# A change to a kernel

A Trainium2 kernel in raw Bass. Each change is traced through the code before it is run; then its result is given, and at the end why.

## The inputs

From the reference program:

~~~python
D_MODEL = 1024
BATCH = 1
SEQ = 512
DEPTH = 2
GRID_W = 64
CTX_LEN = 256
EPS = 1e-6
A_HEADS = 4
A_QK_DIM = 64
A_V_DIM = 2 * A_QK_DIM
B_HEADS = 8
B_HEAD_DIM = 64
A_Q_W = A_HEADS * 2 * A_QK_DIM
A_V_W = A_HEADS * A_V_DIM
B_W = B_HEADS * B_HEAD_DIM
ATTN_SPLITS = [A_Q_W, 2 * A_Q_W, 2 * A_Q_W + A_V_W, 2 * A_Q_W + A_V_W + B_W, 2 * A_Q_W + A_V_W + 2 * B_W]
ATTN_IN_W = 2 * A_Q_W + A_V_W + 3 * B_W
ATTN_OUT_W = A_V_W + B_W
Q_BLOCK = 128
NA_ROWS = 8
NA_COLS = 16
ROPE_BASE = 10000.0
CHUNK = 128
C_GROUPS = 8
C_WIDTH = D_MODEL
C_GROUP_W = C_WIDTH // C_GROUPS
PEER_HEADS = 8
N_KEYS = 128
N_EXPERTS = N_KEYS * N_KEYS
PEER_KEY_DIM = 256
PEER_HALF = PEER_KEY_DIM // 2
PEER_TOPK = 16
PEER_BLOCK = 128
N_ATTN_LAYERS = (DEPTH + 1) // 2
N_CHUNK_LAYERS = DEPTH // 2
kernel_name = "hybrid_diffattn_natten_chunkgmlp_peer_prefix"
_drawn_inputs = setup_inputs
def setup_inputs(seed: int = 0) -> dict:
    key = jax.random.key(seed)
    ks = jax.random.split(key, 26)
    D = D_MODEL
    La, Lc = N_ATTN_LAYERS, N_CHUNK_LAYERS
    def nrm(k, shape, s):
        return jax.random.normal(k, shape, jnp.float32) * s
    return {
        "x": nrm(ks[0], (BATCH, SEQ, D), 1.0),
        "c": nrm(ks[1], (BATCH, D), 1.0),
        "ctx": nrm(ks[2], (BATCH, CTX_LEN, D), 1.0),
        "c_ctx": nrm(ks[3], (D,), 1.0),
        "w_mod": nrm(ks[4], (DEPTH, D, 6 * D), D ** -0.5),
        "b_mod": nrm(ks[5], (DEPTH, 6 * D), 0.02),
        "attn_w_in": nrm(ks[6], (La, D, ATTN_IN_W), D ** -0.5),
        "attn_w_out": nrm(ks[7], (La, ATTN_OUT_W, D), ATTN_OUT_W ** -0.5),
        "lambda_q1": nrm(ks[8], (La, A_QK_DIM), 0.1),
        "lambda_k1": nrm(ks[9], (La, A_QK_DIM), 0.1),
        "lambda_q2": nrm(ks[10], (La, A_QK_DIM), 0.1),
        "lambda_k2": nrm(ks[11], (La, A_QK_DIM), 0.1),
        "subln_g": 1.0 + nrm(ks[12], (La, A_V_DIM), 0.05),
        "na_rpb": nrm(ks[13], (La, B_HEADS, 2 * NA_ROWS - 1, 2 * NA_COLS - 1), 0.5),
        "chunk_w_in": nrm(ks[14], (Lc, D, 2 * C_WIDTH), D ** -0.5),
        "chunk_b_in": nrm(ks[15], (Lc, 2 * C_WIDTH), 0.02),
        "chunk_ln_g": 1.0 + nrm(ks[16], (Lc, C_WIDTH), 0.05),
        "chunk_ln_b": nrm(ks[17], (Lc, C_WIDTH), 0.02),
        "chunk_w_s": nrm(ks[18], (Lc, C_GROUPS, CHUNK, CHUNK), CHUNK ** -0.5),
        "chunk_b_s": 1.0 + nrm(ks[19], (Lc, C_GROUPS, CHUNK), 0.05),
        "chunk_w_out": nrm(ks[20], (Lc, C_WIDTH, D), C_WIDTH ** -0.5),
        "peer_w_query": nrm(ks[21], (DEPTH, D, PEER_HEADS * PEER_KEY_DIM), D ** -0.5),
        "peer_sub_keys": nrm(ks[22], (DEPTH, PEER_HEADS, 2, N_KEYS, PEER_HALF), PEER_HALF ** -0.5),
        "peer_u": nrm(ks[23], (DEPTH, N_EXPERTS, D), D ** -0.5),
        "peer_v": nrm(ks[24], (DEPTH, N_EXPERTS, D), PEER_HEADS ** -0.5),
        "final_norm_g": 1.0 + nrm(ks[25], (D,), 0.05),
    }
def setup_inputs(seed=0):
    import zlib
    import numpy as np
    out = dict(_drawn_inputs(seed))
    spreads = {}
    factors = {'lambda_k1': 5.891, 'lambda_q2': 6.397, 'chunk_b_in': 3.39, 'chunk_ln_b': 4.607}
    for name, (base, spread) in spreads.items():
        noise = np.random.default_rng([zlib.crc32(name.encode()), seed]).standard_normal(out[name].shape)
        drawn = base * np.exp(spread * noise) if base else spread * noise
        out[name] = jnp.asarray(drawn.astype(out[name].dtype))
    for name, factor in factors.items():
        out[name] = (out[name] * factor).astype(out[name].dtype)
    return out
~~~

## The kernel

This version passes the check below. Parts that the changes do not touch are left out, as marked.

~~~python
import math
from contextlib import ExitStack
import numpy as np
import concourse.bass as bass
from concourse import mybir
F32 = mybir.dt.float32
F32R = mybir.dt.float32r
U32 = mybir.dt.uint32
ACT = mybir.ActivationFunctionType
ALU = mybir.AluOpType
AX = mybir.AxisListType.X
P = 128
D = 1024
KT = D // P
T = 512
TT = T // P
TC = 256
TK = T + TC
KK = TK // P
CW = 512
NMOD = 6 * D // CW
GRID_W = 64
NA_ROWS, NA_COLS = 8, 16
HA, HB, DH = 4, 8, 64
QK_SCALE = DH ** -0.5
LAM_INIT = 0.8 - 0.6 * math.exp(-0.3 * 0)
EPS = 1e-6
PH, NKEY, TOPK = 8, 128, 16
HP = 2 * PH
NE = NKEY * NKEY
DEPTH = 2
NEG = -3.0e38
MASKED = -1.0e30
RING = 3
TOK = 8
NB = P // TOK
# ... lines 37 to 45 left out
NHI = NKEY // TOPK
# ... lines 47 to 53 left out
class Chain:
    def __init__(self, eng, sem, start=0):
        self.eng, self.sem, self.n = eng, sem, start
    def __call__(self, ins):
        self.n = self.n + 1
        ins.then_inc(self.sem, 1)
        self.eng.wait_ge(self.sem, self.n)
def backbone(nc, a, out):
    with ExitStack() as ctx:
        def sb(name, kib, shape, dt=F32):
            return nc.alloc_sbuf_tensor_at(name, shape, dt, offset=BASE + int(kib * 1024))
        def sem(name):
            return ctx.enter_context(nc.semaphore(name))
        hT = sb("hT", 0, [P, KT, T])
        mods = sb("mods", 16, [P, DEPTH, 6 * KT, 2])
        ones = sb("ones", 16.75, [P, P])
        ident = sb("ident", 17.25, [P, P])
        iota = sb("iota", 17.75, [P, P])
        cond = sb("cond", 18.25, [P, KT, 2])
        condS = sb("condS", 18.375, [P, KT, 2])
        bmod = sb("bmod", 18.5, [P, DEPTH, 6 * KT])
        fing = sb("fing", 19, [P, KT])
        rinv = sb("rinv", 20, [P, T])
        rms = rinv
        bu = sb("bu", 22, [P, KT])
        iota8 = sb("iota8", 22.75, [P, NHI])
        carrier = sb("carrier", 22.6875, [P, 1])
        iota16 = sb("iota16", 22.125, [P, TOPK])
        lamv = sb("lamv", 22.25, [P, 8])
        sublg = sb("sublg", 22.5, [P, 1])
        subg8 = sb("subg8", 22.53125, [P, 1])
        ones_row = sb("ones_row", 19.25, [1, P])
        lamtmp = sb("lamtmp", 104, [P, 2, DH])
        lamin = sb("lamin", 23, [P, 4, DH])
        xm = sb("xm", 24, [P, KT, T])
        sq = sb("sq", 108, [P, 2, T])
# ... lines 90 to 96 stand in the diff
        kaT = sb("kaT", 64, [P, HA, TK])
        qbT = sb("qbT", 76, [P, HB // 2, T])
        kbT = sb("kbT", 84, [P, HB // 2, TK])
        va = sb("va", 96, [P, KK, CW])
        vb = sb("vb", 108, [P, KK, CW])
        cosT = sb("cosT", 120, [P, T])
        sinT = sb("sinT", 122, [P, T])
        ropein = sb("ropein", 124, [P, 2, T])
        rot = sb("rot", 132, [P, P])
        mask = sb("mask", 132.5, [P, GRID_W])
# ... lines 107 to 178 left out
        ps = ctx.enter_context(nc.psum_tensor("ps", [P, 8, T], F32))
        def wide(pair):
            return ps[:, 2 * pair:2 * pair + 2, :].rearrange("p b n -> p (b n)")
        NIN, NOUT, NQ, NGI = 6, 2, 4, 4
# ... lines 183 to 185 left out
        W_IN = 0
# ... lines 187 to 191 left out
        NFIRST = 2 * D // CW
        NCH = DEPTH * NMOD
        slot_of, landed_by, before = [], [], []
        taken = [[] for _ in range(RING + 1)]
        for n, (kind, layer, c) in enumerate(chunks):
# ... lines 197 to 202 left out
        in_jobs = []
# ... lines 204 to 206 left out
        def columns(c, f, x):
            slot = slots[W_IN + c]
            return lambda k: (slot[:, k, f * P:(f + 1) * P], x[:, k, :])
        def tokens(c, x, tt):
            slot = slots[W_IN + c]
            return lambda k: (x[:, k, tt * P:(tt + 1) * P], slot[:, k, :])
        for c, (name, dst) in enumerate((("rope", qaT), ("rope", kaT), ("v", va), ("copy", qbT), ("copy", kbT),
                                         ("v", vb))):
            if name == "v":
                for tt in range(TT):
                    in_job("copy", c, CW, dst[:, tt, :], tokens(c, xm, tt))
                for tt in range(TC // P):
                    in_job("copy", c, CW, dst[:, TT + tt, :], tokens(c, xc, tt))
                continue
            for f in range(4):
                in_job(name, c, T, dst[:, f, 0:T], columns(c, f, xm))
            if c in (1, 4):
# ... lines 224 to 230 stand in the diff
        mod_read = sem("mod_read")
        macc_ready = sem("macc_ready")
        cond_ready = sem("cond_ready")
        mod_ready = sem("mod_ready")
        dve_step = sem("dve_step")
        lam_sum = sem("lam_sum")
        lam_exp = sem("lam_exp")
        lam_ready = sem("lam_ready")
        sq_ready = sem("sq_ready")
        sq_used = sem("sq_used")
        ms_ready = sem("ms_ready")
        rms_ready = sem("rms_ready")
# ... lines 243 to 246 left out
        rinv_ready = sem("rinv_ready")
        x_scaled = sem("x_scaled")
        x_ready = sem("x_ready")
# ... lines 250 to 310 left out
        v_gelu = sem("v_gelu")
        v_normed = sem("v_normed")
        u_mm = sem("u_mm")
        u_gelu = sem("u_gelu")
        sv_mm = sem("sv_mm")
# ... lines 316 to 324 stand in the diff
            for qt in range(TT):
                units.append(("diff", h, qt))
        for h in range(HB):
            for qt in range(TT):
                units.append(("near", h, qt))
        job_of = []
        njobs = 0
        for kind, h, qt in units:
            job_of.append(njobs)
# ... lines 334 to 341 stand in the diff
               (W_GIN + 2, u_mm, 4), (W_GIN + 3, u_mm, KT), (W_GOUT, h_mm, KT + 4), (W_GOUT + 1, h_mm, 2 * KT)]
        def mixhi_of(i):
            return mixhi[0 if i < 2 * KT else 1][i % 4]
        def mix_slot(i):
            return slot_of[MIX[i // KT][0]]
# ... lines 347 to 350 left out
        def query_tile(layer, n):
            return slot_of[W_Q[layer] + n // 4], slice(n % 4 * P, n % 4 * P + P)
        def pair_of(m):
            return m // 2 % 3, slice(m % 2 * P, m % 2 * P + P)
        def up_bank(m):
            return ps[:, m % 2, :]
        def hot_bank(half):
            return ps[:, 2 + half % 4, :]
# ... lines 359 to 365 left out
        def chunk_used(n):
            kind, layer, c = chunks[n]
            if kind == "attn_in":
                return proj_mm, sum(job[4] <= c for job in in_jobs)
            if kind == "attn_out":
                return h_mm, 4 * (c + 1)
            if kind == "gate_out":
                return h_mm, KT + 4 * (c + 1)
            if kind == "query":
                return q_mm, layer * HP + 4 * (c + 1)
            return (v_mm, TT * (c + 1)) if c < 2 else (u_mm, 4 * (c - 1))
        block = ctx.enter_context(nc.Block())
        @block.sync
# ... lines 379 to 384 stand in the diff
                kind, layer, c = chunks[n]
# ... lines 386 to 413 stand in the diff
                load_chunk(n)
            for h in range(HB):
                if h < 2:
                    sp.wait_ge(proj_mm, len(in_jobs))
                else:
                    sp.wait_ge(bias_used, h - 1)
                sp.dma_start(btab[:, h % 2, :, :], a["btab"][h]).then_inc(bias_in[h % 2], 16)
            load_chunk(W_Q0 + 2)
            sp.wait_ge(mix_used, 1)
            load_chunk(W_Q0 + 3)
            sp.dma_start(keysT[:, :, :], a["keysT"][0]).then_inc(keys_in, 16)
            load_chunk(W_Q0)
            load_chunk(W_Q0 + 1)
            def load_V(layer, m):
                if m >= 3:
                    sp.wait_ge(V_split, layer * NT + m - 2)
                elif m == 2:
# ... lines 431 to 451 left out
            def peer_loads(layer):
# ... lines 453 to 484 left out
                for m in range(NT):
# ... lines 486 to 491 left out
                    if layer == 0 and 16 <= m < 16 + RING:
                        load_chunk(W_GIN + m - 16)
                    if layer == 0 and m == 24:
                        for dst, name in ((lng, "ln_g"), (lnb, "ln_b"), (bsb, "b_s")):
                            sp.dma_start(dst[tuple(slice(None) for _ in dst.shape)],
# ... lines 497 to 502 left out
            for n in range(W_GIN + RING, len(chunks)):
                load_chunk(n)
            sp.wait_ge(h_mm, KT + 1)
            peer_loads(1)
            for k in range(KT):
                sp.wait_ge(x_scaled, 5 * KT + k + 1)
                sp.dma_start(out[k * P:(k + 1) * P, :], xm[:, k, :]).then_inc(stored, 16)
# ... lines 510 to 519 stand in the diff
                        added, count = ((h_added, n_mixer[0]), (dn_added, n_peer[0]),
# ... lines 521 to 533 stand in the diff
                    nc.scalar.activation(to[:, k, :], dst[:, k, :], ACT.Identity,
                                         bias=mods[:, layer, sh + k, who:who + 1]).then_inc(x_ready, 1)
            def split_mix(i0, i1):
                for i in range(i0, i1):
                    n = MIX[i // KT][0]
                    if i % KT == 0:
                        act_e.wait_ge(w_in[slot_of[n]], landed_by[n])
# ... lines 541 to 549 stand in the diff
                    nc.scalar.copy(dst, bank).then_inc(proj_out, 1)
                else:
                    at_least(act_e, rope_out, rope - 1)
                    nc.scalar.copy(ropein[:, rope % 2, :], bank).then_inc(rope_raw, 1)
            act_e.wait_ge(lam_sum, 1)
            nc.scalar.activation(lamv[:, 2:4], lamv[:, 0:2], ACT.Exp).then_inc(lam_exp, 1)
            def evac_probsT(u):
                act_e.wait_ge(probsT_mm, u + 1)
                at_least(act_e, av_mm, u - 1)
                nc.scalar.copy(ATbuf[:, u % 2, :], wide(2)[:, 0:TK]).then_inc(probsT_ready, 1)
            def finish(u):
                evac_probsT(u)
                kind, h, qt = units[u]
                if kind == "diff" and qt == TT - 1:
                    act_e.wait_ge(oms_ready, h + 1)
                    nc.scalar.activation(osq[:, :], osq[:, :], ACT.Sqrt).then_inc(orms_ready, 1)
            for u, (kind, h, qt) in enumerate(units):
                j = job_of[u]
                for m in range(2 if kind == "diff" else 1):
                    act_e.wait_ge(nmax_ready, j + m + 1)
                    first_over = [w for w in range(u) if job_of[w] <= j + m - 4]
                    if first_over:
                        act_e.wait_ge(probs_ready, first_over[-1] + 1)
                    src = wide((j + m) % 2)[:, 0:TK] if kind == "diff" else Sbuf[:, (j + m) % 2, :]
# ... lines 574 to 578 left out
            act_e.wait_ge(av_mm, HEAD_END)
# ... lines 580 to 582 left out
            act_e.wait_ge(o_normed, HA)
            act_e.wait_ge(o_out, len(units))
# ... lines 585 to 587 left out
            def split_query(layer, n):
                w = W_Q[layer] + n // 4
                slot, cols = query_tile(layer, n)
                if n % 4 == 0:
                    act_e.wait_ge(w_in[slot], landed_by[w])
                if n >= 3:
                    act_e.wait_ge(q_mm, layer * HP + n - 2)
# ... lines 595 to 598 left out
            def peer_route(layer):
                def scores_out(n):
                    i = layer * HP + n
                    act_e.wait_ge(score_done, i + 1)
                    nc.scalar.copy(S[:, n, :, :].rearrange("p r n -> p (r n)"), ps[:, 4 + n % 2, :]
                                   ).then_inc(S_ready, 1)
                def split_U(m):
                    slot, cols = pair_of(m)
                    act_e.wait_ge(U_in[slot], 16 * sum(w % 3 == slot for w in range(m // 2 + 1))
                                  + 16 * layer * sum(w % 3 == slot for w in range(NG)))
                    if m >= 3:
                        act_e.wait_ge(up_mm, layer * NT + m - 2)
                    else:
                        act_e.wait_ge(q_mm, layer * HP + HP + m - 2)
                    nc.scalar.copy(Uhi[(HP + m) % 3][:, :, :], Uraw[slot][:, :, cols]).then_inc(U_hi, 1)
                split_query(layer, 2)
                for n in range(HP):
                    i = layer * HP + n
                    act_e.wait_ge(q_mm, i + 1)
                    at_least(act_e, score_done, i - 1)
                    nc.scalar.copy(qT[n % 2][:, :], ps[:, 2 + n % 2, :]).then_inc(q_out, 1)
# ... lines 620 to 626 left out
                def gelu(m):
                    i = layer * NT + m
                    act_e.wait_ge(up_mm, i + 1)
                    at_least(act_e, act_stored[m % 2], 16 * (i // 2))
                    nc.scalar.activation(act_st[m % 2][:, :], up_bank(m), ACT.Gelu_apprx_tanh).then_inc(act_done, 1)
                def gates_out(b):
# ... lines 633 to 635 left out
                    for i in range(2):
                        half = (layer * TT * NB + b) * 2 + i
                        act_e.wait_ge(G_mm, half + 1)
                        t0 = b * TOK % CHT + 4 * i
                        nc.scalar.copy(G_st[c % 2][:, :, t0:t0 + 4].rearrange("p i t -> p t i"),
                                       hot_bank(half).rearrange("p (t i) -> p t i", t=4)).then_inc(G_out, 1)
                for m in range(NT):
# ... lines 643 to 645 left out
                    if m in EXP_AT:
                        r = EXP_AT[m]
                        act_e.wait_ge(gate_logits, layer * TT + r + 1)
# ... lines 649 to 655 left out
            def split_V(layer, m):
                act_e.wait_ge(V_in[m % 3], 16 * sum(w % 3 == m % 3 for w in range(m + 1))
                              + 16 * layer * sum(w % 3 == m % 3 for w in range(NT)))
                if m >= 3:
                    act_e.wait_ge(dn_mm, layer * (NT - 1) + m - 2)
# ... lines 661 to 664 left out
            def v_out(c):
                for tt in range(TT):
                    act_e.wait_ge(v_mm, c * TT + tt + 1)
                    nc.scalar.activation(vsb[:, tt, c * CW:(c + 1) * CW], ps[:, c * TT + tt, :],
                                         ACT.Gelu_apprx_tanh).then_inc(v_gelu, 1)
            def u_out(c):
                for f in range(4 * c, 4 * c + 4):
                    act_e.wait_ge(u_mm, f + 1)
                    nc.scalar.activation(uT[:, f, :], ps[:, f, :], ACT.Gelu_apprx_tanh,
                                         bias=bu[:, f:f + 1]).then_inc(u_gelu, 1)
# ... lines 675 to 683 left out
            act_e.wait_ge(var_ready, 1)
            nc.scalar.activation(rstd[:, 0, :], rstd[:, 0, :], ACT.Sqrt).then_inc(std_ready, 1)
# ... lines 686 to 690 left out
            for k in range(KT):
                act_e.wait_ge(y_ready, k + 1)
                nc.scalar.copy(yhi[:, k, :], yT[:, k, :]).then_inc(y_hi, 1)
            split_mix(6 * KT + 4, 8 * KT)
            norm(4, lambda: first_queries(1))
            peer_route(1)
            peer_dense(1)
            norm(5)
        @block.tensor
        def _(pe):
# ... lines 701 to 729 stand in the diff
                nc.tensor.matmul(ps[:, 4 + rope % 2, :], rot[:, :], ropein[:, rope % 2, :],
                                 start=True, stop=True).then_inc(rope_mm, 1)
            for j, (kind, bank, _, rope, c, operands) in enumerate(in_jobs):
                n = W_IN + c
                chunk_landed(n)
                if j >= 4:
                    before = in_jobs[j - 4]
                    if before[0] == "rope":
# ... lines 738 to 744 stand in the diff
                if j >= 1 and in_jobs[j - 1][0] == "rope":
                    rotate(in_jobs[j - 1][3])
                for i, at in enumerate(MOD_AT):
                    if at == j - 2:
                        modulation(NFIRST + i)
            pe.wait_ge(proj_out, sum(job[0] == "copy" for job in in_jobs))
            pe.wait_ge(rope_out, 2 * HA)
            def scores(u):
                kind, h, qt = units[u]
                for m in range(2 if kind == "diff" else 1):
# ... lines 755 to 763 left out
                    for c0, c1 in ((0, T), (T, TK)):
                        mm = nc.tensor.matmul(wide(j % 2)[:, c0:c1], q[lo:lo + DH, f, qt * P:(qt + 1) * P],
                                              kx[lo:lo + DH, f, c0:c1], start=True, stop=True)
                    mm.then_inc(score_mm, 1)
            def av(u):
# ... lines 769 to 771 left out
                for kt in range(KK):
                    if kind == "diff":
                        dst, v = ps[:, 6, qt * P:(qt + 1) * P], va[:, kt, h * P:(h + 1) * P]
                    else:
                        lo = DH * (h % 2)
                        dst, v = ps[lo:lo + DH, 6, qt * P:(qt + 1) * P], vb[:, kt, h * DH:(h + 1) * DH]
                    mm = nc.tensor.matmul(dst, v, ATbuf[:, u % 2, kt * P:(kt + 1) * P],
                                          start=(kt == 0), stop=(kt == KK - 1))
                mm.then_inc(av_mm, 1)
                if kind == "diff" and qt == TT - 1:
                    pe.wait_ge(osq_ready, h + 1)
                    nc.tensor.matmul(ps[:, 6, :], ones[:, :], osq[:, :], start=True, stop=True).then_inc(osum_mm, 1)
                    pe.wait_ge(oms_ready, h + 1)
            scores(0)
            for u in range(len(units) + 2):
                if u + 1 < len(units):
                    scores(u + 1)
                if 1 <= u <= len(units):
                    pe.wait_ge(probs_ready, u)
                    at_least(pe, probsT_ready, u - 1)
                    for kt in range(KK):
                        mm = nc.tensor.transpose(wide(2)[:, kt * P:(kt + 1) * P],
                                                 Abuf[:, (u - 1) % 2, kt * P:(kt + 1) * P], ident[:, :])
                    mm.then_inc(probsT_mm, 1)
# ... lines 796 to 799 left out
            def mix_products(g, ready, count, tile, sem, bias=None):
                for k in range(KT):
                    pe.wait_ge(mix_split, g * KT + k + 1)
                    pe.wait_ge(ready, count + k + 1)
                    for j in range(4):
                        bank = ps[:, g % 2 * 4 + j, :]
                        for i, (w, x) in enumerate(tile(g, k, j)):
                            mm = nc.tensor.matmul(bank, w, x, start=(k == 0 and i == 0),
                                                  stop=(k == KT - 1 and i == 2 and bias is None))
                        if k == KT - 1:
                            if bias is not None:
                                mm = bias(g, bank)
                            mm.then_inc(sem, 1)
                    if k < KT - 1:
                        mm.then_inc(mix_used, 1)
# ... lines 815 to 829 left out
            def peer_route(layer):
                def key_scores(n):
# ... lines 832 to 834 left out
                    for r in range(TT):
                        mm = nc.tensor.matmul(ps[:, 4 + n % 2, r * P:(r + 1) * P], qT[n % 2][:, r * P:(r + 1) * P],
# ... lines 837 to 839 left out
                for n in range(HP):
# ... lines 841 to 844 left out
                    for k in range(KT):
# ... lines 846 to 848 left out
                        for j, (w, x) in enumerate(((hi, xhi), (hi, xlo), (lo, xhi))):
                            mm = nc.tensor.matmul(ps[:, 2 + n % 2, :], w, x[:, k, :],
# ... lines 851 to 855 left out
                def turn_picks(r):
# ... lines 857 to 859 left out
                    for n in range(4):
                        mm = nc.tensor.transpose(ps[:, 6 + r % 2, n * P:(n + 1) * P],
                                                 pick[r][:, n, :, :].rearrange("p h k -> p (h k)"), ident[:, :])
                    mm.then_inc(pickT_mm, 1)
                def up(m):
# ... lines 865 to 868 left out
                    for k in range(KT):
                        hi, lo = Uhi[(HP + m) % 3][:, k, :], Ulo[slot][:, k, cols]
                        for j, (w, x) in enumerate(((hi, xhi), (hi, xlo), (lo, xhi))):
                            mm = nc.tensor.matmul(up_bank(m), w, x[:, k, :],
                                                  start=(k == 0 and j == 0), stop=(k == KT - 1 and j == 2))
                    mm.then_inc(up_mm, 1)
                def gate_weights(b):
                    n = layer * TT * NB + b
                    pe.wait_ge(hot_ready, n + 1)
                    for i in range(2):
                        half = n * 2 + i
                        at_least(pe, G_out, half - 3)
                        for t in range(4 * i, 4 * i + 4):
                            mm = nc.tensor.matmul(hot_bank(half)[:, t % 4 * P:(t % 4 + 1) * P],
# ... lines 883 to 890 left out
            def peer_dense(layer):
                pe.wait_ge(G_out, (layer + 1) * T // 4)
                pe.wait_ge(pickT_out, (layer + 1) * TT)
                for m in range(NT):
# ... lines 895 to 897 left out
                    for d in range(KT):
# ... lines 899 to 901 left out
                        for j, (w, x) in enumerate(((Vhi, Hhi), (Vhi, Hlo), (Vlo, Hhi))):
                            mm = nc.tensor.matmul(down_bank(d), w[m % 3][:, cols], x[m % 3][:, :],
                                                  start=(m == 0 and j == 0), stop=(m == NT - 1 and j == 2))
                        if m == NT - 1:
                            mm.then_inc(dn_last, 1)
                    if m < NT - 1:
                        mm.then_inc(dn_mm, 1)
# ... lines 909 to 922 left out
            for g in range(KT):
                at_least(pe, y_ready, g - 1)
                for tt in range(TT):
                    mm = nc.tensor.matmul(ps[:, 4 + g % 2, tt * P:(tt + 1) * P], vsb[:, tt, g * P:(g + 1) * P],
                                          wsT[:, g, :], start=True, stop=True)
                mm.then_inc(sv_mm, 1)
# ... lines 929 to 937 left out
        def _(pool):
# ... lines 939 to 965 left out
        @block.vector
        def _(dve):
            step = Chain(dve, dve_step)
            def modulation(layer, n0, n1, who):
                dve.wait_ge(mod_mm, NFIRST if (layer, n0) == (0, 0) else NCH)
# ... lines 971 to 977 stand in the diff
                    if n0 <= sc < n1:
# ... lines 979 to 994 stand in the diff
                hi, lo = SPLIT_AS[n]
                for k in range(KT):
                    dve.wait_ge(x_ready, n * KT + k + 1)
                    nc.vector.scalar_tensor_tensor(out=lo[:, k, :], in0=dst[:, k, :],
                                                   scalar=mods[:, layer, sh + k, who:who + 1],
                                                   in1=hi[:, k, :].bitcast(F32), op0=ALU.add, op1=ALU.subtract
                                                   ).then_inc(x_split, 1)
            def sum_chunk(i):
                at_least(dve, mod_mm, i - 1)
                for half in range(2):
# ... lines 1005 to 1033 stand in the diff
                        if at == j - 1:
                            sum_chunk(NFIRST + i)
                if kind != "rope":
                    continue
                dve.wait_ge(rope_raw, rope + 1)
                at_least(dve, rope_out, rope)
                step(nc.vector.tensor_tensor(ropetmp[:, 0, :], ropein[:, rope % 2, :], cosT[:, :], ALU.mult))
                dve.wait_ge(rope_mm, rope + 1)
                step(nc.vector.tensor_tensor(ropetmp[:, 1, :], ps[:, 4 + rope % 2, :], sinT[:, :], ALU.mult))
                nc.vector.tensor_tensor(dst, ropetmp[:, 0, :], ropetmp[:, 1, :], ALU.add).then_inc(rope_out, 1)
            modulation(0, g1, 6 * KT, 1)
            modulation(1, 0, 6 * KT, 1)
# ... lines 1046 to 1048 left out
            step(nc.vector.tensor_scalar(lamv[:, 5:6], lamv[:, 4:5], -LAM_INIT, None, ALU.add))
            def maxima(u):
                kind, h, qt = units[u]
                for m in range(2 if kind == "diff" else 1):
# ... lines 1053 to 1058 left out
                    if kind == "diff":
                        step(nc.vector.tensor_reduce(mx[:, j:j + 1], wide(j % 2)[:, 0:TK], AX, ALU.max))
                        nc.vector.tensor_scalar(nmx[:, j:j + 1], mx[:, j:j + 1], -QK_SCALE, None,
                                                ALU.mult).then_inc(nmax_ready, 1)
# ... lines 1063 to 1065 left out
                    bias = nc.vector.scalar_tensor_tensor(
# ... lines 1067 to 1075 left out
                    nc.vector.tensor_scalar(nmx[:, j:j + 1], mx[:, j:j + 1], -1.0, None,
                                            ALU.mult).then_inc(nmax_ready, 1)
            def probabilities(u):
# ... lines 1079 to 1084 left out
                dst = Abuf[:, u % 2, :]
                if kind == "diff":
# ... lines 1087 to 1089 left out
                    nc.vector.scalar_tensor_tensor(out=dst, in0=Ebuf[:, j % 4, :], scalar=rz[:, j:j + 1], in1=dst,
                                                   op0=ALU.mult, op1=ALU.add).then_inc(probs_ready, 1)
                else:
                    nc.vector.tensor_scalar(dst, Ebuf[:, j % 4, :], rz[:, j:j + 1], None,
                                            ALU.mult).then_inc(probs_ready, 1)
            def outputs(u):
# ... lines 1096 to 1103 left out
                nc.vector.tensor_copy(oT[:, h, cols], ps[:, 6, cols]).then_inc(o_out, 1)
# ... lines 1105 to 1107 left out
                nc.vector.tensor_tensor(osq[:, :], oT[:, h, :], oT[:, h, :], ALU.mult).then_inc(osq_ready, 1)
# ... lines 1109 to 1113 left out
                nc.vector.scalar_tensor_tensor(out=oT[:, h, :], in0=oT[:, h, :], scalar=subg8[:, :],
                                               in1=orinv[:, :], op0=ALU.mult, op1=ALU.mult).then_inc(o_normed, 1)
# ... lines 1116 to 1138 left out
            def peer_route(layer):
                def picks(r):
# ... lines 1141 to 1164 left out
                    for a0, a1, nb in ((0, FULL, TOPK), (FULL, TOPK, SHORT)):
                        shape = [P, PH, a1 - a0, nb]
# ... lines 1167 to 1187 left out
                    shape = [P, PH, TOPK, TOPK]
# ... lines 1189 to 1217 left out
                def one_hots(r):
                    tile = layer * TT + r
                    dve.wait_ge(pickT_out, tile + 1)
                    for half in range(2):
# ... lines 1222 to 1227 left out
                        shape = [P, P // 2, NHI]
# ... lines 1229 to 1332 left out
    axis, half, i = d // 32, d % 32 // 16, d % 16
# ... lines 1334 to 1337 left out
    rot = np.zeros((P, P), f)
    rot[p + 16 * (1 - 2 * half), p] = 2 * half - 1
    col = p % GRID_W
    first = np.clip(col - NA_COLS // 2, 0, GRID_W - NA_COLS)[:, None]
    key = np.arange(GRID_W)[None, :]
    mask = np.where((key >= first) & (key < first + NA_COLS), 0.0, MASKED).astype(f)
    return {
        "ones": np.full((P, P), 1.0 / D, f), "ident": np.eye(P, dtype=f),
        "iota": np.tile(np.arange(P, dtype=f), (P, 1)), "iota16": np.tile(np.arange(TOPK, dtype=f), (P, 1)),
        "iota8": np.tile(np.arange(0, NKEY, TOPK, dtype=f), (P, 1)),
# ... lines 1348 to 1392 left out
~~~

## The check

Each version is built for the chip and then run in the instruction-level simulator with its race detector on. The run must end, and the outputs must be finite and agree with the reference within bounds. A version can fail by a data race, a semaphore race, a deadlock, NaN or inf, wrong values, a read of memory that it has not written, or a refusal by the build. The simulator fills memory that was never written with NaN and refuses most reads of bytes that still belong to an earlier tile.

## Change 1, to the kernel above

~~~diff
--- before.py
+++ after.py
@@ -90,7 +90,9 @@
         ring = [sb(f"ring{n}", 134 + 16 * n, [P, KT, CW]) for n in range(RING + 1)]
         modw = [sb(f"modw{n}", at, [P, KT // 2, CW]) for n, at in enumerate((182, 190, 48))]
         macc = sb("macc", 128, [P, 2, CW])
-        maccx = sb("maccx", 56, [P, 2, CW])
+        modall = sb("modall", 56, [P, 2 * D // CW, KT, CW])
+        rinvc = sb("rinvc", 124, [P, TC])
+        sq0 = sb("sq0", 198, [P, 2, T])
         xc = sb("xc", 40, [P, KT, TC])
         ctxT = sb("ctxT", 48, [P, KT, TC])
         qaT = sb("qaT", 56, [P, HA, T])
@@ -224,7 +226,10 @@
                 for f in range(4):
                     in_job("copy", c, TC, dst[:, f, T:TK], columns(c, f, xc))
         consts_in = sem("consts_in")
-        x_in = sem("x_in")
+        h_in = sem("h_in")
+        ctx_in = sem("ctx_in")
+        tab_in = sem("tab_in")
+        modall_in = sem("modall_in")
         w_in = [sem(f"w_in{n}") for n in range(RING + 1)]
         mod_mm = sem("mod_mm")
         mod_in = [sem(f"mod_in{n}") for n in range(3)]
@@ -316,9 +321,9 @@
         y_ready = sem("y_ready")
         stored = sem("stored")
         NH1 = 2 * NFIRST
-        mslot = [m % 2 if m < NH1 else m % 3 for m in range(2 * NCH)]
-        mbefore = [max([w for w in range(m) if mslot[w] == mslot[m]], default=None) for m in range(2 * NCH)]
-        mlanded = [16 * (1 + sum(mslot[w] == mslot[m] for w in range(m))) for m in range(2 * NCH)]
+        mslot = [m % 3 for m in range(2 * NCH)]
+        mbefore = [m - 3 if m - 3 >= NH1 else None for m in range(2 * NCH)]
+        mlanded = [16 * (1 + sum(mslot[w] == mslot[m] for w in range(NH1, m))) for m in range(2 * NCH)]
         MOD_AT = [1 + i * (len(in_jobs) - 5) // (NCH - NFIRST) for i in range(NCH - NFIRST)]
         units = []
         for h in range(HA):
@@ -334,8 +339,10 @@
             njobs += 2 if kind == "diff" else 1
         HEAD_END = HA * TT
         sh1, sc1, g1, sh2, sc2, g2 = [KT * n for n in range(6)]
-        NORMS = [(ctxT, TC, xc, 0, sh1, sc1, 1), (hT, T, xm, 0, sh1, sc1, 0), (hT, T, xm, 0, sh2, sc2, 0),
+        NORMS = [(hT, T, xm, 0, sh1, sc1, 0), (ctxT, TC, xc, 0, sh1, sc1, 1), (hT, T, xm, 0, sh2, sc2, 0),
                  (hT, T, xm, 1, sh1, sc1, 0), (hT, T, xm, 1, sh2, sc2, 0), (hT, T, xm, None, None, None, 0)]
+        SQ = [sq0, sq0, sq, sq, sq, sq]
+        RINV = [rinv, rinvc, rinv, rinv, rinv, rinv]
         NORM_BANK = [6, 6, 0, 2, 0, 2]
         SPLIT_AS = {2: (xhi, xlo), 3: (ghi, glo), 4: (xhi, xlo)}
         MIX = [(W_OUT, h_mm, 4), (W_OUT + 1, h_mm, KT), (W_GIN, v_mm, TT), (W_GIN + 1, v_mm, 2 * TT),
@@ -379,6 +386,7 @@
         def _(sp):
             sp.dma_start(cond[:, :, :], a["cond"]).then_inc(consts_in, 16)
             sp.dma_start(bmod[:, :, :], a["b_mod"]).then_inc(consts_in, 16)
+            sp.dma_start(ones[:, :], a["ones"]).then_inc(consts_in, 16)
             def load_chunk(n):
                 if before[n] is not None:
                     sp.wait_ge(*chunk_used(before[n]))
@@ -386,28 +394,34 @@
                 sp.dma_start(slots[n][:, :, :],
                              a[kind][layer].rearrange("(k p) n -> p k n", p=P)[:, :, c * CW:(c + 1) * CW]
                              ).then_inc(w_in[slot_of[n]], 16)
-            sp.dma_start(hT[:, :, :], a["xT"].rearrange("(k p) t -> p k t", p=P)).then_inc(x_in, 16)
-            sp.dma_start(ctxT[:, :, :], a["ctxT"].rearrange("(k p) t -> p k t", p=P)).then_inc(x_in, 16)
-            for dst, name in ((ones, "ones"), (ident, "ident"), (iota, "iota"), (iota16, "iota16"), (iota8, "iota8"),
-                              (fing, "final_g"), (bu, "bu"), (cosT, "cosT"), (sinT, "sinT"), (rot, "rot"),
-                              (mask, "mask"), (sublg, "subln_g"), (lamin, "lam"), (ones_row, "ones_row")):
-                sp.dma_start(dst[tuple(slice(None) for _ in dst.shape)], a[name]).then_inc(x_in, 16)
+            sp.dma_start(hT[:, :, :], a["xT"].rearrange("(k p) t -> p k t", p=P)).then_inc(h_in, 16)
+            sp.dma_start(ctxT[:, :, :], a["ctxT"].rearrange("(k p) t -> p k t", p=P)).then_inc(ctx_in, 16)
+            for c in range(NFIRST):
+                sp.dma_start(modall[:, c, :, :],
+                             a["w_mod"][0].rearrange("(k p) n -> p k n", p=P)[:, :, c * CW:(c + 1) * CW]
+                             ).then_inc(modall_in, 16)
+                if c == 0:
+                    for dst, name in ((cosT, "cosT"), (sinT, "sinT"), (rot, "rot"), (lamin, "lam"),
+                                      (sublg, "subln_g")):
+                        sp.dma_start(dst[tuple(slice(None) for _ in dst.shape)], a[name]).then_inc(tab_in, 16)
+                if c >= 2:
+                    load_chunk(W_IN + c - 2)
+            for dst, name in ((ident, "ident"), (iota, "iota"), (iota16, "iota16"), (iota8, "iota8"),
+                              (fing, "final_g"), (bu, "bu"), (mask, "mask"), (ones_row, "ones_row")):
+                sp.dma_start(dst[tuple(slice(None) for _ in dst.shape)], a[name]).then_inc(tab_in, 16)
             def load_mod_half(m):
                 if mbefore[m] is not None:
-                    sp.wait_ge(mod_read, mbefore[m] + 1)
-                if m >= NH1 and mslot[m] == 2 and mbefore[m] is None:
-                    sp.wait_ge(x_scaled, KT)
+                    sp.wait_ge(mod_read, mbefore[m] - NH1 + 1)
+                elif mslot[m] == 2:
+                    sp.wait_ge(x_scaled, 2 * KT)
                 layer, c, half = m // (2 * NMOD), m // 2 % NMOD, m % 2
                 sp.dma_start(modw[mslot[m]][:, :, :],
                              a["w_mod"][layer].rearrange("(k p) n -> p k n", p=P)[
                                  :, half * KT // 2:(half + 1) * KT // 2, c * CW:(c + 1) * CW]
                              ).then_inc(mod_in[mslot[m]], 16)
-            for m in range(NH1):
-                load_mod_half(m)
-            events = [(-1 if before[n] is None else chunk_used(before[n])[1], "chunk", n) for n in range(NIN)]
-            events += [(0 if mbefore[m] < NH1 else MOD_AT[mbefore[m] // 2 - NFIRST] + 1, "half", m)
-                       for m in range(NH1, 2 * NCH) if mbefore[m] is not None]
-            events += [(0, "half", m) for m in range(NH1, 2 * NCH) if mbefore[m] is None]
+            events = [(-1 if before[n] is None else chunk_used(before[n])[1], "chunk", n) for n in range(2, NIN)]
+            events += [(0 if mbefore[m] is None else MOD_AT[mbefore[m] // 2 - NFIRST] + 1, "half", m)
+                       for m in range(NH1, 2 * NCH)]
             for _, what, n in sorted(events):
                 (load_chunk if what == "chunk" else load_mod_half)(n)
             for n in range(W_OUT, W_OUT + NOUT):
@@ -510,10 +524,13 @@
             sp.wait_ge(stored, 16 * KT)
         @block.scalar
         def _(act_e):
-            act_e.wait_ge(consts_in, 32)
+            act_e.wait_ge(consts_in, 48)
             nc.scalar.activation(condS[:, :, :], cond[:, :, :], ACT.Silu).then_inc(cond_ready, 1)
-            act_e.wait_ge(x_in, 16 * 16)
             def norm(n, while_summed=None):
+                stats(n, while_summed)
+                if NORMS[n][4] is not None:
+                    shift(n)
+            def stats(n, while_summed=None):
                 src, width, dst, layer, sh, sc, who = NORMS[n]
                 for k in range(KT):
                     if n >= 2:
@@ -521,13 +538,13 @@
                                         (h_added, n_mixer[1]), (dn_added, n_peer[1]))[n - 2]
                         act_e.wait_ge(added, count - KT + k + 1)
                     at_least(act_e, sq_used, n * KT + k - 1)
-                    nc.scalar.activation(sq[:, k % 2, 0:width], src[:, k, :], ACT.Square).then_inc(sq_ready, 1)
+                    nc.scalar.activation(SQ[n][:, k % 2, 0:width], src[:, k, :], ACT.Square).then_inc(sq_ready, 1)
                 if while_summed is not None:
                     while_summed()
                 act_e.wait_ge(ms_ready, n + 1)
-                nc.scalar.activation(rms[:, 0:width], rms[:, 0:width], ACT.Sqrt).then_inc(rms_ready, 1)
-                if sh is None:
-                    return
+                nc.scalar.activation(RINV[n][:, 0:width], RINV[n][:, 0:width], ACT.Sqrt).then_inc(rms_ready, 1)
+            def shift(n):
+                src, width, dst, layer, sh, sc, who = NORMS[n]
                 for k in range(KT):
                     act_e.wait_ge(x_scaled, n * KT + k + 1)
                     to = SPLIT_AS[n][0] if n in SPLIT_AS else dst
@@ -541,9 +558,13 @@
                     if i >= 4:
                         act_e.wait_ge(*mix_read(i - 4))
                     nc.scalar.copy(mixhi_of(i)[:, :], slots[n][:, i % KT, :]).then_inc(mix_hi, 1)
+            act_e.wait_ge(h_in, 16)
+            stats(0)
+            act_e.wait_ge(ctx_in, 16)
+            stats(1)
             act_e.wait_ge(mod_ready, 1)
-            norm(0)
-            norm(1)
+            shift(0)
+            shift(1)
             for j, (kind, bank, dst, rope, _, _) in enumerate(in_jobs):
                 act_e.wait_ge(proj_mm, j + 1)
                 if kind == "copy":
@@ -701,29 +722,38 @@
             def chunk_landed(n):
                 pe.wait_ge(w_in[slot_of[n]], landed_by[n])
             def modulation(i):
-                pe.wait_ge(macc_ready, i + 1)
+                pe.wait_ge(macc_ready, i - NFIRST + 1)
                 if i == NFIRST:
                     pe.wait_ge(mod_ready, 1)
                 for j in range(4):
-                    for who, acc in enumerate((macc, maccx) if i < NFIRST else (macc,)):
-                        col = (4 * i + j) * 2 + who
-                        mm = nc.tensor.matmul(ps[:, 7, col:col + 1], acc[:, i % 2, j * P:(j + 1) * P],
-                                              ones[:, 0:1], start=True, stop=True)
+                    col = (4 * i + j) * 2
+                    mm = nc.tensor.matmul(ps[:, 7, col:col + 1], macc[:, i % 2, j * P:(j + 1) * P],
+                                          ones[:, 0:1], start=True, stop=True)
                 mm.then_inc(mod_mm, 1)
-            pe.wait_ge(x_in, 16 * 16)
-            for i in range(NFIRST):
-                modulation(i)
+            def modulation_by_rows(i):
+                pe.wait_ge(modall_in, 16 * (i + 1))
+                for j in range(4):
+                    col = (4 * i + j) * 2
+                    for k in range(KT):
+                        mm = nc.tensor.matmul(ps[:, 7, col:col + 2], modall[:, i, k, j * P:(j + 1) * P],
+                                              condS[:, k, :], start=(k == 0), stop=(k == KT - 1))
+                mm.then_inc(mod_mm, 1)
             def norm(n):
                 width = NORMS[n][1]
                 for k in range(KT):
                     pe.wait_ge(sq_ready, n * KT + k + 1)
-                    nc.tensor.matmul(ps[:, NORM_BANK[n], 0:width], ones[:, :], sq[:, k % 2, 0:width],
+                    nc.tensor.matmul(ps[:, NORM_BANK[n], 0:width], ones[:, :], SQ[n][:, k % 2, 0:width],
                                      start=(k == 0), stop=(k == KT - 1)).then_inc(sq_used, 1)
+            pe.wait_ge(consts_in, 48)
+            pe.wait_ge(cond_ready, 1)
             norm(0)
-            pe.wait_ge(rinv_ready, 1)
+            pe.wait_ge(ms_ready, 1)
             norm(1)
+            for i in range(NFIRST):
+                pe.wait_ge(modall_in, 16 * (i + 1))
+                modulation_by_rows(i)
+            pe.wait_ge(tab_in, 16 * 13)
             pe.wait_ge(rinv_ready, 2)
-            pe.wait_ge(x_ready, 2 * KT)
             def rotate(rope):
                 pe.wait_ge(rope_raw, rope + 1)
                 at_least(pe, rope_out, rope - 1)
@@ -738,7 +768,11 @@
                         pe.wait_ge(rope_raw, before[3] + 1)
                     else:
                         pe.wait_ge(proj_out, j - 3 - before[3])
+                if c == 1 and in_jobs[j - 1][4] == 0:
+                    pe.wait_ge(x_ready, 2 * KT)
                 for k in range(KT):
+                    if j == 0:
+                        pe.wait_ge(x_ready, k + 1)
                     w, x = operands(k)
                     mm = nc.tensor.matmul(bank, w, x, start=(k == 0), stop=(k == KT - 1))
                 mm.then_inc(proj_mm, 1)
@@ -971,7 +1005,7 @@
                 col = 2 * 6 * KT * layer
                 sums = ps[:, 7, col + 2 * n0:col + 2 * n1].rearrange("p (n w) -> p n w", w=2)[:, :, 0:who]
                 step(nc.vector.scalar_tensor_tensor(
-                    out=mods[:, layer, n0:n1, 0:who], in0=sums, scalar=float(D),
+                    out=mods[:, layer, n0:n1, 0:who], in0=sums, scalar=1.0 if (layer, n0) == (0, 0) else float(D),
                     in1=bmod[:, layer, n0:n1].unsqueeze(2).to_broadcast([P, n1 - n0, who]),
                     op0=ALU.mult, op1=ALU.add))
                 for sc in (sc1, sc2):
@@ -979,16 +1013,23 @@
                         step(nc.vector.tensor_scalar(mods[:, layer, sc:sc + KT, 0:who],
                                                      mods[:, layer, sc:sc + KT, 0:who], 1.0, None, ALU.add))
             def norm(n):
+                stats(n)
+                scaled(n)
+            def stats(n):
+                width, inv = NORMS[n][1], RINV[n]
+                dve.wait_ge(sq_used, (n + 1) * KT)
+                nc.vector.tensor_scalar(inv[:, 0:width], ps[:, NORM_BANK[n], 0:width], EPS, None, ALU.add
+                                        ).then_inc(ms_ready, 1)
+                dve.wait_ge(rms_ready, n + 1)
+                nc.vector.reciprocal(inv[:, 0:width], inv[:, 0:width]).then_inc(rinv_ready, 1)
+            def scaled(n):
                 src, width, dst, layer, sh, sc, who = NORMS[n]
-                dve.wait_ge(sq_used, (n + 1) * KT)
-                nc.vector.tensor_scalar(rms[:, 0:width], ps[:, NORM_BANK[n], 0:width], EPS, None, ALU.add).then_inc(ms_ready, 1)
-                dve.wait_ge(rms_ready, n + 1)
-                nc.vector.reciprocal(rinv[:, 0:width], rms[:, 0:width]).then_inc(rinv_ready, 1)
+                inv = RINV[n]
                 dve.wait_ge(rinv_ready, n + 1)
                 for k in range(KT):
                     scale = fing[:, k:k + 1] if sc is None else mods[:, layer, sc + k, who:who + 1]
                     nc.vector.scalar_tensor_tensor(out=dst[:, k, :], in0=src[:, k, :], scalar=scale,
-                                                   in1=rinv[:, 0:width], op0=ALU.mult, op1=ALU.mult
+                                                   in1=inv[:, 0:width], op0=ALU.mult, op1=ALU.mult
                                                    ).then_inc(x_scaled, 1)
                 if n not in SPLIT_AS:
                     return
@@ -1005,29 +1046,28 @@
                     m = 2 * i + half
                     dve.wait_ge(mod_in[mslot[m]], mlanded[m])
                     for k in range(KT // 2):
-                        for who, acc in enumerate((macc, maccx) if i < NFIRST else (macc,)):
-                            w, c = modw[mslot[m]][:, k, :], condS[:, half * (KT // 2) + k, who:who + 1]
-                            if m % 2 == 0 and k == 0:
-                                ins = nc.vector.tensor_scalar(acc[:, i % 2, :], w, c, None, ALU.mult)
-                            else:
-                                ins = nc.vector.scalar_tensor_tensor(out=acc[:, i % 2, :], in0=w, scalar=c,
-                                                                     in1=acc[:, i % 2, :], op0=ALU.mult, op1=ALU.add)
+                        w, c = modw[mslot[m]][:, k, :], condS[:, half * (KT // 2) + k, 0:1]
+                        if half == 0 and k == 0:
+                            ins = nc.vector.tensor_scalar(macc[:, i % 2, :], w, c, None, ALU.mult)
+                        else:
+                            ins = nc.vector.scalar_tensor_tensor(out=macc[:, i % 2, :], in0=w, scalar=c,
+                                                                 in1=macc[:, i % 2, :], op0=ALU.mult, op1=ALU.add)
                         if k < KT // 2 - 1:
                             step(ins)
                     ins.then_inc(mod_read, 1)
-                    dve.wait_ge(mod_read, m + 1)
+                    dve.wait_ge(mod_read, m - NH1 + 1)
                 dve.sem_inc(macc_ready, 1)
-            dve.wait_ge(x_in, 16 * 16)
+            dve.wait_ge(consts_in, 48)
+            stats(0)
+            stats(1)
+            modulation(0, 0, g1, 2)
+            dve.sem_inc(mod_ready, 1)
+            scaled(0)
+            scaled(1)
+            dve.wait_ge(tab_in, 16 * 13)
             step(nc.vector.tensor_tensor(lamtmp[:, :, :], lamin[:, 0:4:2, :], lamin[:, 1:4:2, :], ALU.mult))
             step(nc.vector.tensor_reduce(lamv[:, 0:2], lamtmp[:, :, :], AX, ALU.add))
             nc.vector.tensor_scalar(subg8[:, :], sublg[:, :], 1.0 - LAM_INIT, None, ALU.mult).then_inc(lam_sum, 1)
-            dve.wait_ge(cond_ready, 1)
-            for i in range(NFIRST):
-                sum_chunk(i)
-            modulation(0, 0, g1, 2)
-            dve.sem_inc(mod_ready, 1)
-            norm(0)
-            norm(1)
             for j, (kind, _, dst, rope, _, _) in enumerate(in_jobs):
                 if j >= 1:
                     for i, at in enumerate(MOD_AT):
~~~

### Trace

1. The hunks, in order.
- Buffers: `maccx` goes. `modall` (56 KiB, `[P, 4, 8, 512]`), `rinvc` (124) and `sq0` (198) arrive.
- Semaphores: `x_in` becomes `h_in`, `ctx_in`, `tab_in`, and `modall_in` is added.
- `mslot`, `mbefore`, `mlanded` are rebased at `NH1 = 8`, with three slots.
- `NORMS` 0 and 1 swap, and `SQ` and `RINV` are added.
- SP: `ones` moves to `consts_in`. Four `modall` loads, chunks 0 and 1 and 13 tables follow, and `events` is rebuilt.
- ACT: `norm` splits into `stats` and `shift`.
- PE: `modulation_by_rows` is new, the norms move ahead of it, and there are new `x_ready` waits.
- DVE: scale 1.0 for the first modulation, `stats`/`scaled`, `sum_chunk` for `i >= 4` only, and `lam` work moved later.

2. Space. `modall` is 4*8*512*4 = 65,536 bytes, so 56 to 120 KiB, and `cosT` starts at 120. It covers `qaT`, `kaT`, `qbT`, `kbT`, `va`, `vb`, `lamtmp` and `sq`. `rinvc` takes 124 to 125, inside `ropein`. `sq0` takes 198 to 202. `ring3` ends at 182+16 = 198. Other names at 198 and the value of `BASE` are left out. The Trainium skill's SBUF page gives about 208 KiB usable.

3. Do the later tenants wait for `modall` to be read? DVE's `lamtmp` write follows `modulation(0, 0, g1, 2)`, which waits `mod_mm >= 4`, incremented by the last row matmul of each chunk. The projection outputs come after `mod_ready`, `x_scaled` and `proj_mm`. `sq` is first used at norm 2. Closed. For `lamtmp` at 104 against `va` tile 4: ACT reaches that job (j = 16) after waiting `rope_out >= 6`, which DVE issues after the `lam` operations. Closed.

4. `rinvc` against `ropein`: ACT writes `ropein[:, 0, :]` after `shift(1)`, whose last wait is `x_scaled >= 16`, so every read of `rinvc` is finished. Closed.

5. Statistics. ACT at n=0, k=2 waits `sq_used >= 1`; at n=1, k=0 it waits 7, and matmul 7 is the last reader of `sq0` half 0. At n=1, k=7 it waits 14, the last read of half 1 being matmul k=5 of that norm. Bank 6: PE waits `ms_ready >= 1` before `norm(1)`, and that increment is on DVE's read of bank 6. DVE then waits `sq_used >= 16`. The Sqrt and reciprocal in place are joined by `ms_ready`, `rms_ready` and `rinv_ready`. Closed.

6. Row modulation values. Stationary `modall[:, i, k, j*P:(j+1)*P]` is 128 by 128 and moving `condS[:, k, :]` is 128 by 2, so `ps[:, 7, col:col+2]` gets both conditions. There is no `ones` factor of 1/D, and the scale is 1.0. Groups in bank 7 run one after another; a later start clears bits and leaves finished data. Last columns for i=3, j=3 are 30 and 31, and DVE reads 0 to 31. `modulation(4)` waits `mod_ready`. Values close.

7. Who orders `condS` for DVE, now that its `cond_ready` wait is gone? PE waits `cond_ready`, then increments `mod_mm`, and DVE waits for 4. Closed. `bmod` is covered by `dve.wait_ge(consts_in, 48)`, the full count of three DMAs.

8. Tables: 5 + 8 = 13 transfers, waited as `16 * 13` by PE and DVE, a full total. `hT` and `ctxT` each have their own semaphore with one transfer, and reach DVE through ACT's squares and PE.

9. `modall_in`. SP issues, for c = 0, 1, 2, 3, `sp.dma_start(modall[:, c, :, :], ...).then_inc(modall_in, 16)`. Between them stand only table loads and, for c = 2 and 3, `load_chunk(0)` and `load_chunk(1)`. Nothing printed there waits for a `modall` transfer: `before` for those first chunks is set in a left-out part, but a `chunk_used` wait on projections could not be met at that point. So up to four transfers are in flight on one semaphore, total 64.

10. PE waits `pe.wait_ge(modall_in, 16 * (i + 1))`, that is 16, 32, 48, 64. Does 16 mean chunk 0 landed? Each transfer spans 128 partitions, so 16 engines each add 1 when their own share lands. Engine 0 may have added its 1 for chunk 0 and its 1 for chunk 1 while engine 5 has added nothing: the value can reach 16 with engine 5's partitions of chunk 0 absent. The Trainium skill's DMA page says this directly: with two DMAs in flight on one semaphore, the wait for 16·(k+1) can pass before DMA k has fully landed, and it asks for one semaphore per in-flight slot.

11. Could ring order on the shared SP queue rescue it? The same page orders an increment only after earlier writes of its own SDMA engine, and says completion is not FIFO per issuing engine. The waits for 16, 32 and 48 stay open; only 64 is a true total. The doubled wait in `modulation_by_rows` has the same threshold and adds nothing.

12. Is this how the rest is built? `w_in` and `mod_in` are per slot, with a reload gated on the previous reader, and `bias_in[h % 2]` is split too. `consts_in` and `tab_in` are waited at their totals. `modall_in` is the printed exception.

13. Rebased halves. m=8 uses slot 2, waits `x_scaled >= 16`, and replaces `ctxT` after its last read. m=9 and 10 go to slots 0 and 1 unguarded, first use. m=11 waits `mod_read >= 1`, its count after half 8, and `mlanded[11]` = 32. m=47 waits `mod_read >= 37`, which half 44 gives. Each slot has one load in flight past the reader. Closed.

14. Deadlock. Sorted events begin chunk 2, halves 8, 9, 10, 11, 12, 13, 14, then chunk 3 with `proj_mm >= 4`. Half 14 needs `sum_chunk(5)`, run by DVE at j=3, while PE has chunks 0 to 2 through job 17. Chunk 4 has key 12 and is needed at job 22; chunk 5 has key 18 and is needed at job 30. `modulation(4)` waits `macc_ready >= 1`, given by DVE at j=2. No cycle appears.

15. Projection waits. Job 0 waits `x_ready` k+1, and ACT shifts `xm` first. Job 4 waits 16, ahead of the first `xc` job at j=8. Closed.

16. Weighing. Overlays, counts, values and event order close. The fault is the shared `modall_in`: waits at 16, 32 and 48 can be met by increments of different transfers. It is met early, at PE's first row modulation. The resulting stale read of `modall` would be a data race, but the ambiguous wait comes before it, so a semaphore race is the expected report.

Verdict before the run: it fails with a semaphore race (chance of passing: 8 in 100).

### Result

The version failed with a semaphore race.

~~~text
SemaphoreRace: PE (I-6578) waits for semaphore $104 modall_in >= 16, which can be met by SP (I-212) (incremented it to 16) and also by SP (I-221) (incremented it to 64): on hardware the wait may pass after either.
~~~

## Trying a fix

Step 10 found this: the refused wait is PE's `modall_in >= 16`, with SP's I-212 and I-221 bringing the count to 16 and 64. Each of the four `modall` loads needs its own semaphore. The thresholds 32 and 48 share the slip, as does the doubled wait.

~~~diff
--- before.py
+++ after.py
@@ -230,5 +230,5 @@
         ctx_in = sem("ctx_in")
         tab_in = sem("tab_in")
-        modall_in = sem("modall_in")
+        modall_in = [sem(f"modall_in{c}") for c in range(NFIRST)]
         w_in = [sem(f"w_in{n}") for n in range(RING + 1)]
         mod_mm = sem("mod_mm")
@@ -400,5 +400,5 @@
                 sp.dma_start(modall[:, c, :, :],
                              a["w_mod"][0].rearrange("(k p) n -> p k n", p=P)[:, :, c * CW:(c + 1) * CW]
-                             ).then_inc(modall_in, 16)
+                             ).then_inc(modall_in[c], 16)
                 if c == 0:
                     for dst, name in ((cosT, "cosT"), (sinT, "sinT"), (rot, "rot"), (lamin, "lam"),
@@ -732,5 +732,5 @@
                 mm.then_inc(mod_mm, 1)
             def modulation_by_rows(i):
-                pe.wait_ge(modall_in, 16 * (i + 1))
+                pe.wait_ge(modall_in[i], 16)
                 for j in range(4):
                     col = (4 * i + j) * 2
@@ -751,5 +751,4 @@
             norm(1)
             for i in range(NFIRST):
-                pe.wait_ge(modall_in, 16 * (i + 1))
                 modulation_by_rows(i)
             pe.wait_ge(tab_in, 16 * 13)
~~~

Each semaphore now gets one transfer's 16 increments, so 16 is its full total and chunk `i` has landed before PE reads it. `NFIRST` is 4 and is defined earlier, so three semaphores are added; the message's number 104 leaves likely room under 256. The dropped doubled wait changes no order. The main risk is a second fault behind the first, such as an unprinted tenant at `sq0`, but the printed overlays and counts appear closed. Chance of passing: 86 in 100.

The patched version passed the check.

The run confirms the cause: four semaphores, each awaited at one load's full 16, cure the fault and keep the prefetch; nothing of the change is given up. The patched version was not run on a chip. That each load "needs its own semaphore" is too strong: a single wait for 64, the true total, would also be sound. The room under 256 rested on left-out lines, and the build bears it out. No other place to mend shows.

## Why change 1 failed

The rule comes from the Trainium skill's DMA page: while two DMAs are in flight on one semaphore, a count below their joint total does not show which of them has landed.

Before the change these weights came in halves on `mod_in`, one semaphore per slot, and each reload waited for `mod_read`. The shared `x_in` was awaited only at its total.

A chip would be exposed too: the matmul could read partitions of `modall` that have not landed. The page reports stale partitions from this pattern in another program; for this kernel it is not run.

The trace in hindsight. Steps 9 to 11 decided it, and they hold but for one detail of step 9: `load_chunk(1)` follows the fourth `modall` load instead of standing between two of them, and nothing turns on that. Recounted: 36 jobs, 13 tables, `mlanded[11]` = 32 and 37 for half 47 also hold. The patched version's pass shows that no second fault in the overlays, statistics, halves or event order stops the check. The space total in step 2 rested on the unseen `BASE`, and the ring reuse in steps 9 and 14 on left-out lines for `slot_of` and `before`; the pass supports both for the simulator.

To carry over. When a change prefetches several DMAs at once and consumes them one by one, check that no partial-count wait falls on a semaphore shared by transfers in flight; wait for the full total or give each transfer in flight its own semaphore.
